# A change to a kernel

A Trainium2 kernel in Tile for eight cores. Each change is traced through the code before it is run; then its result is given, and at the end why.

## The inputs

From the reference program:

~~~python
D_MODEL = 1024
BATCH = 1
SEQ = 1024
DEPTH = 1
D_PLE = 256
D_FF = 2816
MLSTM_HEADS = 4
MLSTM_HEAD_DIM = 128
MLSTM_WIDTH = MLSTM_HEADS * MLSTM_HEAD_DIM
GMLP_HEADS = 4
GMLP_HEAD_DIM = 128
GMLP_WIDTH = GMLP_HEADS * GMLP_HEAD_DIM
MIX_WIDTH = MLSTM_WIDTH + GMLP_WIDTH
CHUNK = 128
CONV_WIDTH = 4
N_NORMS = 8
EPS = 1e-6
IN_COLS = 4 * MLSTM_WIDTH + 2 * MLSTM_HEADS + 2 * GMLP_WIDTH
kernel_name = "hybrid_mlstm_gmlp_macaron_block"
_first_inputs = setup_float32
_narrow_inputs = setup_float32
~~~

The reference program's inputs, by name, type and shape, before any split over the cores:

~~~text
x: bfloat16 [1, 1024, 1024]
p: bfloat16 [1, 1, 1024, 256]
ffn1_gu: bfloat16 [1, 1024, 5632]
ffn1_down: bfloat16 [1, 2816, 1024]
ffn2_gu: bfloat16 [1, 1024, 5632]
ffn2_down: bfloat16 [1, 2816, 1024]
w_in: bfloat16 [1, 1024, 3080]
conv_w: bfloat16 [1, 4, 1024]
conv_b: bfloat16 [1, 1024]
b_if: bfloat16 [1, 8]
mh_norm_g: bfloat16 [1, 512]
gmlp_ln_g: bfloat16 [1, 512]
gmlp_ln_b: bfloat16 [1, 512]
w_spatial: bfloat16 [1, 4, 128, 128]
b_spatial: bfloat16 [1, 4, 128]
w_out: bfloat16 [1, 1024, 1024]
w_ple: bfloat16 [1, 256, 1024]
w_ple_gate: bfloat16 [1, 1024, 1024]
norm_g: bfloat16 [1, 8, 1024]
~~~

## The kernel

This version passes the check below. Parts that the changes do not touch are left out, as marked.

~~~python
import functools
import numpy as np
import ml_dtypes
import concourse.bass as bass
from concourse import mybir
from concourse.kernels.custom_comms.operand import DstId, remote_transfer
from concourse.libnrt import PhysicalAddress, get_dma_mask_from_physical, logical_to_physical_core_id
F32 = mybir.dt.float32
BF = mybir.dt.bfloat16
A = mybir.AluOpType
AF = mybir.ActivationFunctionType
P = 128
EPS = 1e-6
NEG = -1e30
HID = 1408
QK = 128.0 ** -0.5
HALVES = (slice(0, 512), slice(512, 1024))
def input_shard_spec():
    return {"p": (None, None, ("hbm", "core_a", "core_b"), None)}
@functools.cache
def _phys(parity):
    return [logical_to_physical_core_id(c, parity, trn_type="TRN2") for c in range(128)]
def _route(arm, rank):
    me = arm.logical
    ph = _phys(arm.node_id_4 & 1)
    to = ph[me - me % 8 + rank]
    mask = get_dma_mask_from_physical(ph[me], to)
    return DstId(rid=arm.pa.rid, pnc=PhysicalAddress.from_phys(to).pnc), mask
def _tables():
    i = np.arange(P)
    ident = np.eye(P)
    ones = np.ones((P, P))
    upper = (i[:, None] <= i[None, :]).astype(np.float64)
    f32 = np.concatenate([ident, ones, upper], 1).astype(np.float32)
    neg_ts = np.where(i[None, :] > i[:, None], NEG, 0.0)
    bf = np.concatenate([ident, ones, neg_ts], 1).astype(ml_dtypes.bfloat16)
    pair = np.arange(8)[:, None] // 2
    before = np.arange(4)[None, :] < pair
    core = np.concatenate([np.where(before, 0.0, NEG), before * 1.0, (pair == 0) * 1.0, (pair > 0) * 1.0], 1)
    return f32, bf, core.astype(np.float32)
def kernel(tc, ins, outs):
# ... lines 42 to 47 left out
    SYNC = mybir.DependencyInfo(mybir.DependencyClass.Sync, mybir.DependencyReason.DATA)
    with (
        tc.sbuf_pool(name="const", bufs=1) as cp,
        tc.sbuf_pool(name="wts", bufs=1) as wp,
        tc.sbuf_pool(name="act", bufs=1) as ap_,
        tc.sbuf_pool(name="rot", bufs=2) as rp,
        tc.sbuf_pool(name="one", bufs=1) as r1,
        tc.psum_pool(name="ps", bufs=1) as pp,
    ):
        tasks = {}
        V = {}
        E_PE, E_ACT, E_DVE, E_POOL = "pe", "act", "dve", "pool"
        def T(name, eng, dur, deps, fn, alloc=None, free=(), tset=None, net=0.0, at=0.0):
            assert name not in tasks, name
            tasks[name] = dict(name=name, eng=eng, dur=dur, deps=list(deps), fn=fn, alloc=alloc, free=list(free), tset=tset, net=net, at=at, bonus=bonus[0])
        bonus = [0.0]
        BUFS = {"a": 4, "b": 4, "sg_a": 2, "sg_b": 2, "snd_a": 1, "snd_b": 1, "y_a": 1, "y_b": 1, "yg_a": 1, "yg_b": 1}
        def place():
            def hop(a, b):
                return 0.17 if a != b else 0.12 if a == E_DVE else 0.03
            succ = {n: [] for n in tasks}
            for n, t in tasks.items():
# ... lines 70 to 94 left out
            ready = {n for n in tasks if not left[n]}
            index = {n: i for i, n in enumerate(tasks)}
            def earliest(n):
                t = tasks[n]
# ... lines 99 to 142 left out
        def psum(tag, shape, dt=F32):
            return pp.tile(shape, dt, name="bank", tag=f"bank_{tag}", bufs=BUFS[tag])
        def rot(tag, shape, dt, name):
            return (rp if name in ("sg", "dg") else r1).tile(shape, dt, name=name, tag=f"{name}_{tag}")
        recv1 = [ap_.tile([P, 1024], BF, name=f"recv1_{t}") for t in range(2)]
        recv3 = [ap_.tile([P, 1024], BF, name=f"recv3_{t}") for t in range(2)]
        recv5 = ap_.tile([P, 1024], BF, name="recv5")
        halo_in = [ap_.tile([P, 8, 8, 3], BF, name=f"halo_in{t}") for t in range(2)]
        stat_in = [ap_.tile([P, 8, 6], F32, name=f"stat_in{t}") for t in range(2)]
        st_in = [ap_.tile([P, 8, 2, 129], BF, name=f"st_in{t}") for t in range(2)]
        shared = [*recv1, *recv3, recv5, *halo_in, *stat_in, *st_in]
        j_sp = nc.sync.partition_id()
        j_dv = nc.vector.partition_id()
        j_pe = nc.tensor.partition_id()
        j_pl = nc.gpsimd.partition_id()
        jj = j_sp % 2
        seen = cp.tile([P, 16], BF, name="seen")
        nc.vector.memset(seen[:], 0.0)
        seen2 = cp.tile([P, 2], BF, name="seen2")
# ... lines 162 to 164 left out
        rows = cp.tile([P, P], BF, name="rows")
        nc.vector.memset(rows[:], 0.0)
        nc.scalar.dma_start(out=rows[0:64, :], in_=ins["norm_g"][0].rearrange("n (k c) -> (n k) c", c=P))
        cbf = cp.tile([P, 3 * P], BF, name="cbf")
# ... lines 169 to 174 left out
        def load(dst, src, us, limit=0):
            ins_ = nc.sync.dma_start(out=dst, in_=src)
            if limit and len(loads) >= limit:
                tc.add_manual_dep(ins_.ins, loads[-limit].ins.name, SYNC, reason="few loads in flight")
            loads.append(ins_)
            clock[0] += us
            return clock[0] + 0.8
        CH = [(c * 256, 256 if c < 5 else 128) for c in range(6)]
        def load_gu(gu, c, limit=0):
            gv = gu[0].rearrange("(k p) n -> p k n", p=P)
            o, w = CH[c]
            wt = wp.tile([P, 8, 2, w], BF, name=f"gu{c}")
            for s in range(2):
                for ks in (slice(0, 4), slice(4, 8)) if limit else (slice(0, 8),):
                    at = load(wt[:, ks, s, :], gv[:, ks, bass.ds(jj * HID + (s * 2816 + o), w)], 0.95 if limit else 1.6, limit)
            return wt, at
        def load_dn(down, c, limit=0):
            kk = 2 if c < 5 else 1
            wt = wp.tile([P, kk, 1024], BF, name=f"dn{c}")
            dv = down[0, bass.ds(jj * HID + c * 256, kk * P), :].rearrange("(k p) n -> p k n", p=P)
            for k in [slice(i, i + 1) for i in range(kk)] if limit else [slice(0, kk)]:
                at = load(wt[:, k, :], dv[:, k, :], 0.95 if limit else 0.8 * kk, limit)
            return wt, at
        x_sb = [ap_.tile([P, 1024], BF, name=f"x{t}") for t in range(2)]
        def load_x(t):
            return load(x_sb[t][:], ins["x"][0, bass.ds((j_sp // 2) * P + t * 512, P), :], 0.8)
        x_at = [load_x(0)]
        w1 = [load_gu(ins["ffn1_gu"], 0)]
        x_at.append(load_x(1))
        w1.append(load_gu(ins["ffn1_gu"], 1))
        cf = cp.tile([P, 3 * P], F32, name="cf")
        identf, onesf, upperf = (cf[:, i * P:(i + 1) * P] for i in range(3))
        corem = cp.tile([P, 10], F32, name="corem")
        bif = cp.tile([P, 2, 2], BF, name="bif")
        lnb_bc = cp.tile([P, 256], BF, name="lnb_bc")
        bsp = cp.tile([1, 2, P], BF, name="bsp")
        cbr = cp.tile([1, 2, 256], BF, name="cbr")
        wsp = cp.tile([P, 2, P], BF, name="wsp")
        p_sb = cp.tile([P, 256], BF, name="p_sb")
        gbc = {n: cp.tile([P, 1024], BF, name=f"gbc{n}", tag=f"gbc{n % 4}") for n in (1, 3, 5, 7)}
# ... lines 215 to 224 left out
        load(bif[:], ins["b_if"].rearrange("o (g h) -> o g h", g=2)[:, :, bass.ds(jj * 2, 2)].partition_broadcast(P), 0.05)
        load(corem[:], t_core[bass.ds(j_sp, 1), :].partition_broadcast(P), 0.05)
        w1.append(load_gu(ins["ffn1_gu"], 3))
        cf_at = load(cf[:], t_f32[:, :], 0.6)
# ... lines 229 to 235 left out
        w_if = wp.tile([P, 8, 2, 2], BF, name="w_if")
        for s in range(2):
            wif_at = load(w_if[:, :, s, :], wi[:, :, bass.ds(jj * 2 + (2048 + 4 * s), 2)], 0.5, 3)
        w_qk = wp.tile([P, 8, 512], BF, name="wa")
        w_ou = wp.tile([P, 8, 512], BF, name="wb")
        w_vv = wp.tile([P, 8, 512], BF, name="wc")
# ... lines 242 to 247 left out
        w_o = wp.tile([P, 4, 1024], BF, name="w_o")
# ... lines 249 to 256 left out
        w_pl = wp.tile([P, 2, 1024], BF, name="w_pl", tag="wc")
# ... lines 258 to 260 left out
        for h in range(2):
            wt = wp.tile([P, 8, 512], BF, name=("wa", "wb")[h])
            wpg_at.append(load(wt[:], gview[:, :, h * 512:(h + 1) * 512], 3.5, 2))
            w_pg.append(wt)
        neghalf = cp.tile([P, 4], F32, name="neghalf")
        nc.vector.memset(neghalf[:], -0.5)
        euler = cp.tile([P, 16], F32, name="euler")
        nc.vector.memset(euler[:], float(np.e))
        one4 = cp.tile([P, 4], F32, name="one4")
        nc.vector.memset(one4[:], 1.0)
        vt = [ap_.tile([P, 2, 130], BF, name=f"vt{t}") for t in range(2)]
# ... lines 272 to 275 left out
        cols_g = cp.tile([P, 64], F32, name="cols_g")
        nc.vector.tensor_copy(cols_g[:], gT_ps[:])
        def rsqrt_into(r, s):
            nc.gpsimd.tensor_tensor(r, s, neghalf[:, 0:r.shape[-1]], A.pow)
        def exp_small(r, s, n):
            nc.gpsimd.tensor_tensor(r, euler[:, 0:n], s, A.pow)
        def gcol(n):
            return cols_g[:, n * 8:(n + 1) * 8]
# ... lines 284 to 288 left out
        hT1, hT2 = (ap_.tile([P, 11, 2 * P], BF, name=f"hT{i}", tag="hT") for i in (1, 2))
        aT, xnT, fT = ([ap_.tile([P, 8, 3 + P], BF, name=f"{n}{t}", tag=f"T{t}") for t in range(2)] for n in ("aT", "xnT", "fT"))
        eT = ap_.tile([P, 8, 3 + P], BF, name="eT", tag="T0")
        h1 = [ap_.tile([P, 1024], BF, name=f"h1_{t}") for t in range(2)]
        h2 = ap_.tile([P, 2, 1024], BF, name="h2")
        h3 = ap_.tile([P, 1024], BF, name="h3", tag="x0")
        pw = ap_.tile([P, 1024], BF, name="pw", tag="x1")
        cols = cp.tile([P, 20], F32, name="cols")
        cdiag = cp.tile([P, 4, 4, P], BF, name="cdiag")
        mhg, lng = cols[:, 16:18], cols[:, 18:20]
        wsT = cp.tile([P, 2, P], BF, name="wsT")
        Bc = cp.tile([P, 2, P], F32, name="Bc")
        pT = cp.tile([P, 2, P], BF, name="pT")
        fin_sb = ap_.tile([P, 1024], BF, name="fin", tag="h1_0")
        with tc.collective(replica_groups=[list(range(8))], shared_outs=[s[:] for s in shared], sems=28) as cc:
            sems, sent, engines = list(cc.sems), [], set()
            def pair_send(dst, src):
                sem, gone = sems.pop(0), sems.pop()
                sent.append((gone, src))
                for arm in tc.SwitchCoreId([mybir.EngineType.Pool], n=256):
                    to, mask = _route(arm, arm.logical % 8 ^ 1)
                    cc.remote_dma_fused([remote_transfer(dst_ids=[to], dma_engine_mask=mask, remote_sem=sem.sem, src=src, dst=dst)], local_sem=gone)
                    engines.add(mask.bit_count())
                cc.wait_inc(sem, 16, acquire=[dst])
            def sends_done():
                (n,) = engines
                while sent:
                    gone, src = sent.pop(0)
                    cc.wait_inc(gone, n, acquire_for_writing=[src], block_collective=True)
            def broadcast(dst, src, dims):
                sem = sems.pop(0)
                inc = cc.remote_dma_broadcast_einops(dst, src, remote_sem=sem, repeat=f"R p {dims} -> S p R {dims}")
                cc.wait_inc(sem, inc, acquire=[dst])
            def t_rms(pre, tag, src, deps, gain=1.0):
                def square(h):
                    if h == 0:
                        V[pre, "ss"] = rot(tag, [P, 2], F32, "ss_" + pre)
                    junk = rot(tag, [P, 512], BF, "junk")
                    nc.scalar.activation(junk[:], src()[:, HALVES[h]], AF.Square, scale=1 / (32 * gain), accum_out=V[pre, "ss"][:, h:h + 1])
                def total():
                    V[pre, "r"] = r = rot(tag, [P, 2], F32, "r_" + pre)
                    nc.vector.tensor_scalar(r[:, 0:1], V[pre, "ss"][:, 0:1], V[pre, "ss"][:, 1:2], EPS / gain ** 2, A.add, A.add)
                def power():
                    rsqrt_into(V[pre, "r"][:, 1:2], V[pre, "r"][:, 0:1])
                T(pre + "sq0", E_ACT, 0.62, deps[0], lambda: square(0))
                T(pre + "sq1", E_ACT, 0.62, [*deps[1], pre + "sq0"], lambda: square(1))
                T(pre + "sum", E_DVE, 0.13, [pre + "sq0", pre + "sq1"], total)
                T(pre + "pow", E_POOL, 0.52, [pre + "sum"], power)
            def t_normT(pre, tag, src, deps, g, dst):
                t_rms(pre, tag, src, deps)
                def diag():
                    V[pre, "dg"] = rot(tag, [P, P], BF, "dg")
                    nc.vector.tensor_scalar(V[pre, "dg"][:], ident, V[pre, "r"][:, 1:2], None, A.mult)
                def trans(q):
                    V[pre, "ps", q] = ps = psum(tag, [P, 4, P])
                    for k in range(4):
                        kk = q * 4 + k
                        nc.tensor.matmul(ps[:, k, :], lhsT=src()[:, kk * P:(kk + 1) * P], rhs=V[pre, "dg"][:], start=True, stop=True)
                def evac(q):
                    gs = gcol(g)[:, q * 4:(q + 1) * 4].unsqueeze(2).broadcast_to([P, 4, P])
                    nc.vector.tensor_tensor(dst[:, q * 4:(q + 1) * 4, :], V[pre, "ps", q][:], gs, A.mult)
                T(pre + "dg", E_DVE, 0.16, [pre + "pow"], diag)
                for q in range(2):
# ... lines 352 to 354 left out
            def t_post(pre, tag, y, ydeps, g, resid, h_out, y_from, gain):
                t_rms(pre, tag, y, ydeps, gain)
                def gain_(h):
                    if h == 0:
                        V[pre, "yg"] = rot(tag, [P, 1024], BF, "yg")
                    nc.vector.tensor_tensor(V[pre, "yg"][:, HALVES[h]], y()[:, HALVES[h]], gbc[g][:, HALVES[h]], A.mult)
                def add(h):
                    sl = HALVES[h]
                    nc.vector.scalar_tensor_tensor(h_out[:, sl], V[pre, "yg"][:, sl], V[pre, "r"][:, 1:2], resid(sl), A.mult, A.add)
                for h in range(2):
                    T(pre + f"yg{h}", E_DVE, 0.335, [*ydeps[h], *([pre + "yg0"] if h else [])], lambda h=h: gain_(h), alloc=None if h else f"yg_{tag}")
                for h in range(2):
                    T(pre + f"ad{h}", E_DVE, 0.66, [pre + "pow", pre + f"yg{h}"], lambda h=h: add(h), free=[y_from, pre + "yg0"])
                return [[pre + "ad0"], [pre + "ad1"]]
            def t_rows(name, tag, lhs, rhs, nk, h, deps, ats, pieces):
                k0 = 0
                for i, n in enumerate(pieces):
                    def mm(i=i, k0=k0, n=n):
                        if i == 0:
                            V[name] = psum(tag, [P, 512])
                        for k in range(k0, k0 + n):
                            nc.tensor.matmul(V[name][:], lhsT=lhs(k), rhs=rhs(k, h), start=(k == 0), stop=(k == nk - 1))
                    T(name + str(i), E_PE, 0.263 * n, [*deps, *([name + str(i - 1)] if i else [])], mm, alloc=tag if i == 0 else None, at=ats[k0 + n - 1])
                    k0 += n
                return name + str(len(pieces) - 1)
            def t_reduce(pre, tag, lhs, rhs, nk, deps, ats, pieces, recv):
                for h in range(2):
                    last = t_rows(pre + f"mm{h}_", tag, lhs, rhs, nk, h, deps, ats, pieces)
                    sl = HALVES[h]
                    def copy(h=h, sl=sl):
                        if h == 0:
                            V[pre, "snd"] = rot(tag, [P, 1024], BF, "snd")
                        nc.scalar.activation(V[pre, "snd"][:, sl], V[pre + f"mm{h}_"][:], AF.Copy)
                    def send(sl=sl):
                        pair_send(recv[:, sl], V[pre, "snd"][:, sl])
                    def add(h=h, sl=sl):
                        if h == 0:
                            V[pre, "y"] = rot(tag, [P, 1024], BF, "y")
                        nc.vector.tensor_tensor(V[pre, "y"][:, sl], V[pre + f"mm{h}_"][:], recv[:, sl], A.add)
                    T(pre + f"cp{h}", E_ACT, 0.48, [last, *([pre + "cp0"] if h else [])], copy, alloc=None if h else f"snd_{tag}")
                    T(pre + f"sd{h}", E_POOL, 1.0, [pre + f"cp{h}", *([pre + "sd0"] if h else [])], send, net=0.2)
                    T(pre + f"y{h}", E_DVE, 0.6, [pre + f"sd{h}", *([pre + "y0"] if h else [])], add, alloc=None if h else f"y_{tag}", free=[pre + f"mm{h}_0"])
                T(pre + "wt", E_POOL, 0.1, [pre + "y1"], sends_done, free=[pre + "cp0"])
                return lambda: V[pre, "y"], [[pre + "y0"], [pre + "y1"]]
            def t_gu(pre, tag, xT, xdeps, ws, dst):
                out = []
                for u in range(6):
                    n = 2 if u < 5 else 1
                    wt, at = ws[u]
                    name = f"{pre}gu{u}_"
                    parts = [(s, mi) for s in range(2) for mi in range(n)]
                    for i, (s, mi) in enumerate(parts):
                        def mm(i=i, s=s, mi=mi, n=n, wt=wt, name=name):
                            if i == 0:
                                V[name] = psum(tag, [P, 2, n, P])
                            for k in range(8):
                                nc.tensor.matmul(V[name][:, s, mi, :], lhsT=wt[:, k, s, mi * P:(mi + 1) * P], rhs=xT[:, k, 3:3 + P], start=(k == 0), stop=(k == 7))
                        T(name + str(i), E_PE, 0.53, [*xdeps, *([name + str(i - 1)] if i else [])], mm, alloc=tag if i == 0 else None, at=at)
                    def sig(n=n, name=name):
                        V[name, "s"] = sg = rot(tag, [P, 2, P], F32, "sg")
                        nc.scalar.activation(sg[:, 0:n, :], V[name][:, 0], AF.Sigmoid)
                    def mul(n=n, name=name):
                        sg = V[name, "s"]
                        nc.vector.tensor_tensor(sg[:, 0:n, :], sg[:, 0:n, :], V[name][:, 0], A.mult)
                    def mul2(n=n, name=name, u=u):
                        nc.vector.tensor_tensor(dst(2 * u, n), V[name, "s"][:, 0:n, :], V[name][:, 1], A.mult)
                    T(name + "sg", E_ACT, 0.05 + 0.11 * n, [name + str(n - 1)], sig, tset="sig", alloc=f"sg_{tag}")
                    T(name + "m", E_DVE, 0.07 + 0.135 * n, [name + "sg"], mul)
# ... lines 423 to 425 left out
            def c_rows():
                V["rT"] = psum("b", [P, 20], BF)
                nc.tensor.transpose(V["rT"][:], rows[64:84, :], ident[64:84, 64:84])
            T("c_rows", E_PE, 0.07, [], c_rows, alloc="b", at=rows_at)
            T("c_cols", E_DVE, 0.09, ["c_rows"], lambda: nc.vector.tensor_copy(cols[:], V["rT"][:]), free=["c_rows"])
            def c_diag(m):
                for tap in range(4):
                    c = m * 4 + tap
                    nc.gpsimd.tensor_scalar(cdiag[:, m, tap, :], ident, cols[:, c:c + 1], None, A.mult)
            for m in range(4):
                T(f"cdiag{m}", E_POOL, 2.3, ["c_cols"], lambda m=m: c_diag(m))
            def c_ws():
                V["wsT"] = psum("b", [P, 2, P], BF)
                for g in range(2):
                    nc.tensor.transpose(V["wsT"][:, g, :], wsp[:, g, :], ident)
            T("c_ws", E_PE, 0.14, [], c_ws, alloc="b", at=lnb_at)
            T("c_wsT", E_DVE, 0.335, ["c_ws"], lambda: nc.vector.tensor_tensor(wsT[:], V["wsT"][:], upperf.unsqueeze(1).broadcast_to([P, 2, P]), A.mult), free=["c_ws"])
            def c_bc():
                V["Bc"] = psum("b", [P, 2, P])
                for g in range(2):
                    nc.tensor.matmul(V["Bc"][:, g, :], lhsT=lnb_bc[:, g * P:(g + 1) * P], rhs=wsT[:, g, :], start=True, stop=False)
                    nc.tensor.matmul(V["Bc"][:, g, :], lhsT=ones_bf[0:1, :], rhs=bsp[:, g, :], start=False, stop=True)
            T("c_bc", E_PE, 0.5, ["c_wsT"], c_bc, alloc="b")
            T("c_Bc", E_DVE, 0.33, ["c_bc"], lambda: nc.vector.tensor_copy(Bc[:], V["Bc"][:]), free=["c_bc"])
            def dn_rhs(ds):
                return lambda k, h: ds[k // 2][0][:, k % 2, HALVES[h]]
            d1_at = [d1[k // 2][1] for k in range(11)]
            d2_at = [d2[k // 2][1] for k in range(11)]
# ... lines 454 to 456 left out
            for t, tag in ((0, "a"), (1, "b")):
# ... lines 458 to 460 left out
                y, yd = t_reduce(f"r1{tag}", tag, lambda k, t=t: hT1[:, k, t * P:(t + 1) * P], dn_rhs(d1), 11, hd, d1_at, (4, 4, 3), recv1[t])
                ad = t_post(f"p1{tag}", tag, y, yd, 1, lambda sl, t=t: x_res[t][:, sl], h1[t], f"r1{tag}y0", 0.5)
                a_deps.append(t_normT(f"n2{tag}", tag, lambda t=t: h1[t], ad, 2, aT[t][:, :, 3:3 + P]))
            def mixer(t, tag):
                bonus[0] = 12.0 * (t == 0)
                ev = a_deps[t]
                N = lambda n: f"m{tag}{n}"
                a = aT[t][:, :, 3:3 + P]
                tl = {}
                def tile_(shape, name, dt=F32):
                    if name not in tl:
                        tl[name] = ap_.tile(shape, dt, name=f"{name}{t}")
                    return tl[name]
                def D(name, eng, dur, deps, fn, **kw):
                    T(N(name), eng, dur, [d[1:] if d[0] == "!" else N(d) if N(d) in tasks else d for d in deps], fn, **kw)
                def fr(*names):
                    return [N(n) for n in names]
# ... lines 478 to 480 left out
                def f_psg():
                    V[tag, "psg"] = psum(tag, [P, 4])
                    for k in range(8):
                        nc.tensor.matmul(V[tag, "psg"][:], lhsT=a[:, k, :], rhs=w_if[:, k].rearrange("p a b -> p (a b)"), start=(k == 0), stop=(k == 7))
# ... lines 485 to 490 left out
                def f_G():
                    V[tag, "psG"] = ps = psum(tag, [P, 2, P])
                    for h in range(2):
                        nc.tensor.matmul(ps[:, h, :], lhsT=nlf[:, h:h + 1].broadcast_to([P, P]), rhs=upperf, start=(h == 0), stop=False, skip_group_check=True)
                        nc.tensor.matmul(ps[:, h, :], lhsT=li[:, h:h + 1].broadcast_to([P, P]), rhs=identf, start=False, stop=(h == 1), skip_group_check=True)
                D("G", E_PE, 1.07, ["sp"], f_G, alloc=tag)
                def f_psb():
                    V[tag, "psb"] = ps = psum(tag, [P, 3, 2])
                    nc.tensor.matmul(ps[:, 0, :], lhsT=onesf, rhs=nlf[:], start=True, stop=True)
                    nc.tensor.matmul(ps[:, 1, :], lhsT=upperf, rhs=nlf[:], start=True, stop=True)
                    nc.tensor.matmul(ps[:, 2, :], lhsT=upperf, rhs=nlf[:], start=True, stop=False)
                    nc.tensor.matmul(ps[:, 2, :], lhsT=identf, rhs=li, start=False, stop=True)
# ... lines 503 to 506 left out
                def f_nbs():
                    nc.vector.tensor_copy(stat[:, 2:4], V[tag, "psb"][:, 0, :])
                    nc.vector.tensor_copy(stat[:, 6:10], V[tag, "psb"][:, 1:3, :].rearrange("p a b -> p (a b)"))
                D("nbs", E_DVE, 0.14, ["psb"], f_nbs, free=fr("psb"))
                D("U", E_DVE, 0.33, ["G"], lambda: nc.vector.tensor_reduce(stat[:, 0:2], V[tag, "psG"][:], mybir.AxisListType.X, A.max))
                D("kwd", E_DVE, 0.07, ["nbs", "U"], lambda: nc.vector.tensor_tensor(kw_[:], gg, stat[:, 0:2], A.subtract))
                D("kwx", E_POOL, 0.67, ["kwd"], lambda: exp_small(kw_[:], kw_[:], 2))
                def f_G2():
                    for h in range(2):
                        nc.tensor.matmul(V[tag, "psG"][:, h, :], lhsT=ident, rhs=neg_ts, start=False, stop=True, skip_group_check=True)
                D("G2", E_PE, 0.14, ["U"], f_G2)
                ET = tile_([P, 2, P], "ET")
                Ml = tile_([P, 4], "Ml")
                def f_Ml():
                    nc.vector.tensor_reduce(Ml[:, 0:2], V[tag, "psG"][:], mybir.AxisListType.X, A.max)
                    nc.vector.tensor_scalar(Ml[:, 2:4], Ml[:, 0:2], -1.0, None, A.mult)
                D("Ml", E_DVE, 0.53, ["G2"], f_Ml)
                def f_ET():
                    for h in range(2):
                        nc.scalar.activation(ET[:, h, :], V[tag, "psG"][:, h, :], AF.Exp, bias=Ml[:, 2 + h:3 + h])
                D("ET", E_ACT, 0.5, ["Ml"], f_ET, tset="exp", free=fr("G"))
                def f_v(i):
                    if i == 0:
                        V[tag, "psv"] = psum(tag, [P, 512])
                    for k in range(4 * i, 4 * i + 4):
                        nc.tensor.matmul(V[tag, "psv"][:], lhsT=a[:, k, :], rhs=w_vv[:, k, :], start=(k == 0), stop=(k == 7))
# ... lines 533 to 538 left out
                def f_bn():
                    bst = tile_([P, 6], "bst")
                    nc.vector.bn_stats(bst[:], vgf[:])
                    nc.vector.bn_aggr(stat[:, 4:6], bst[:])
                D("bn", E_DVE, 0.54, ["vg"], f_bn)
                D("sbc", E_POOL, 0.3, ["bn", "nbs", "U"], lambda: broadcast(stat_in[t][:], stat[:, 0:6], "f"), net=0.75)
                def f_hs():
                    if t == 0:
                        nc.vector.tensor_scalar(aT[0][:, :, 0:3], halo_in[0][:, bass.ds(prev, 1)].squeeze(1), corem[:, 9:10], None, A.mult)
                    else:
                        hsel = tile_([P, 8, 3], "hsel", BF)
                        nc.vector.tensor_scalar(hsel[:], halo_in[0][:, bass.ds(prev, 1)].squeeze(1), corem[:, 8:9], None, A.mult)
                        nc.vector.scalar_tensor_tensor(aT[1][:, :, 0:3], halo_in[1][:, bass.ds(prev, 1)].squeeze(1), corem[:, 9:10], hsel[:], A.mult, A.add)
                D("hs", E_DVE, 0.14 if t == 0 else 0.42, ["hbc", *(["!mahbc"] if t else [])], f_hs)
                raw = tile_([P, 4, 3 + P], "raw", BF)
                qkT = tile_([P, 4, P], "qkT", BF)
                for s, nm in ((1, "k"), (0, "q")):
                    for m in range(2):
                        def f_mm(s=s, m=m, nm=nm):
                            if m == 0:
                                V[tag, "ps" + nm] = psum(tag, [P, 2, 3 + P])
                            for k in range(8):
                                nc.tensor.matmul(V[tag, "ps" + nm][:, m, :], lhsT=w_qk[:, k, ((1 - s) * 2 + m) * P:((1 - s) * 2 + m + 1) * P], rhs=aT[t][:, k, :], start=(k == 0), stop=(k == 7))
                        D(f"{nm}{m}", E_PE, 0.54, ["hs"] if m == 0 else [f"{nm}0"], f_mm, alloc=tag if m == 0 else None, at=win_at[2 if s else 3])
                    if nm == "k":
                        D("kr", E_DVE, 0.338, ["k1"], lambda: nc.vector.tensor_copy(raw[:, 2:4, :], V[tag, "psk"][:]), free=fr("k0"))
                    else:
                        D("qr", E_ACT, 0.3, ["q1"], lambda: nc.scalar.activation(raw[:, 0:2, :], V[tag, "psq"][:], AF.Copy), free=fr("q0"))
                    def f_conv(s=s, nm=nm):
                        V[tag, "pc" + nm] = psc = psum(tag, [P, 2, P])
                        for m in range(2):
                            for tap in range(4):
                                nc.tensor.matmul(psc[:, m, :], lhsT=cdiag[:, s * 2 + m, tap, :], rhs=raw[:, s * 2 + m, tap:tap + P], start=(tap == 0), stop=False)
                            nc.tensor.matmul(psc[:, m, :], lhsT=cbr[:, s, m * P:(m + 1) * P], rhs=ones_bf[0:1, :], start=False, stop=True)
                    D(nm + "c", E_PE, 0.99, [nm + "r", "cdiag0", "cdiag1", "cdiag2", "cdiag3"], f_conv, alloc=tag)
                    def f_sig(nm=nm):
                        V[tag, "s" + nm] = rot(tag, [P, 2, P], F32, "sg")
                        nc.scalar.activation(V[tag, "s" + nm][:], V[tag, "pc" + nm][:], AF.Sigmoid)
                    D(nm + "s", E_ACT, 0.27, [nm + "c"], f_sig, tset="sig", alloc=f"sg_{tag}")
                    D(nm + "m", E_DVE, 0.335, [nm + "s"], lambda s=s, nm=nm: nc.vector.tensor_tensor(qkT[:, s * 2:s * 2 + 2, :], V[tag, "s" + nm][:], V[tag, "pc" + nm][:], A.mult), free=fr(nm + "c", nm + "s"))
                def f_kt():
                    V[tag, "pskt"] = psum(tag, [P, 2, P], BF)
                    for h in range(2):
                        nc.tensor.transpose(V[tag, "pskt"][:, h, :], qkT[:, 2 + h, :], ident)
                D("kt", E_PE, 0.14, ["km"], f_kt, alloc=tag)
                ke = tile_([P, 2, P], "ke", BF)
                def f_ke():
                    for h in range(2):
                        nc.vector.tensor_scalar(ke[:, h, :], V[tag, "pskt"][:, h, :], kw_[:, h:h + 1], QK, A.mult, A.mult)
                D("ke", E_DVE, 0.39, ["kt", "kwx"], f_ke, free=fr("kt"))
                def f_sa():
                    V[tag, "psa"] = psum(tag, [P, 2, 129])
                    for h in range(2):
                        nc.tensor.matmul(V[tag, "psa"][:, h, :], lhsT=ke[:, h, :], rhs=vt[t][:, h, 0:129], start=True, stop=True)
# ... lines 593 to 596 left out
                def f_S():
                    V[tag, "psS"] = psum(tag, [P, 2, P])
                    for h in range(2):
                        nc.tensor.matmul(V[tag, "psS"][:, h, :], lhsT=qkT[:, h, :], rhs=qkT[:, 2 + h, :], start=True, stop=True)
# ... lines 601 to 603 left out
                def f_Pt():
                    V[tag, "psP"] = psum(tag, [P, 2, P], BF)
                    for h in range(2):
                        nc.tensor.transpose(V[tag, "psP"][:, h, :], Pts[:, h, :], ident)
                D("Pt", E_PE, 0.14, ["Pts"], f_Pt, alloc=tag)
                PT = tile_([P, 2, P], "PT", BF)
                D("PT", E_ACT, 0.27, ["Pt"], lambda: nc.scalar.activation(PT[:], V[tag, "psP"][:], AF.Copy), free=fr("Pt"))
                def f_I():
                    V[tag, "psI"] = psum(tag, [P, 2, 129])
                    for h in range(2):
                        nc.tensor.matmul(V[tag, "psI"][:, h, :], lhsT=PT[:, h, :], rhs=vt[t][:, h, 0:129], start=True, stop=True)
# ... lines 615 to 620 left out
                UA = tile_([P, 2], "UA")
# ... lines 622 to 625 left out
                def f_w():
                    sv = stat_in[t][:].rearrange("p (q w) f -> p w f q", w=2)
                    nc.vector.tensor_copy(st[:], sv[:, bass.ds(par, 1), 0:4, :].squeeze(1))
                    if t == 0:
                        nc.vector.memset(cum[:, :, 0:1], 0.0)
                    else:
                        nc.vector.tensor_copy(cum[:, :, 0:1], V["cum"][:, :, 4:5])
                    for h in range(2):
                        nc.vector.tensor_tensor_scan(cum[:, h, 1:5], one4[:], st[:, 2 + h, :], 0.0 if t == 0 else V["cum"][:, h, 4:5], A.mult, A.add)
                    nc.vector.tensor_tensor(uu[:], st[:, 0:2, :], cum[:, :, 0:4], A.add)
                    nc.vector.tensor_tensor(wq, uu[:], negm, A.add)
                    nc.vector.tensor_reduce(mx[:, 0, :], wq, mybir.AxisListType.X, A.max)
                    if t == 0:
                        nc.vector.tensor_scalar(mx[:, 0, :], mx[:, 0, :], 0.0, None, A.max)
                        nc.vector.tensor_reduce(UA[:], uu[:], mybir.AxisListType.X, A.max)
                    nc.vector.tensor_tensor(wq, wq, mx[:, 0, :].unsqueeze(2).broadcast_to([P, 2, 4]), A.subtract)
                    if t == 0:
                        nc.vector.tensor_scalar(UA[:], UA[:], 0.0, None, A.max)
                        nc.vector.tensor_tensor(wA, uu[:], UA[:].unsqueeze(2).broadcast_to([P, 2, 4]), A.subtract)
                        V.update(cum=cum, UA=UA)
                D("w", E_DVE, 1.65 - 0.35 * t, ["sbc", *(["!maw"] if t else [])], f_w)
                def f_w2():
                    own = cum[:, :, bass.ds(pair, 1)].squeeze(2)
                    nc.vector.tensor_tensor(alpha, mx[:, 0, :], own, A.subtract)
                    if t == 1:
                        nc.vector.tensor_tensor(alpha0, V["UA"][:], own, A.subtract)
                    nc.vector.tensor_tensor(mx[:, 1, :], alpha, Ml[:, 0:2], A.max)
                    if t == 1:
                        nc.vector.tensor_tensor(mx[:, 1, :], mx[:, 1, :], alpha0, A.max)
                    nc.vector.tensor_tensor(alpha, alpha, mx[:, 1, :], A.subtract)
                    nc.vector.tensor_tensor(beta, Ml[:, 0:2], mx[:, 1, :], A.subtract)
                    nc.vector.tensor_tensor(em, nb_, mx[:, 1, :], A.subtract)
                    if t == 1:
                        nc.vector.tensor_tensor(alpha0, alpha0, mx[:, 1, :], A.subtract)
                D("w2", E_DVE, 0.7 + 0.3 * t, ["w", "Ml"], f_w2)
                def f_ex():
                    if t == 0:
                        nc.scalar.activation(ex[:, 0:22], ex[:, 0:22], AF.Exp)
                    else:
                        nc.scalar.activation(wq, wq, AF.Exp)
                        nc.scalar.activation(ex[:, 16:24], ex[:, 16:24], AF.Exp)
                D("ex", E_ACT, 0.11 + 0.25 * t, ["w2"], f_ex, tset="exp")
                tmpI = tile_([P, 2, 129], "tmpI")
                def f_tmpI():
                    for h in range(2):
                        nc.scalar.activation(tmpI[:, h, :], V[tag, "psI"][:, h, :], AF.Copy, scale=beta[:, h:h + 1])
                D("tmpI", E_ACT, 0.5, ["I", "ex"], f_tmpI, free=fr("I"))
                gO = tile_([P, 2, P], "gO", BF)
                gU = tile_([P, 2, P], "gU", BF)
                for i, nm in enumerate("ou"):
                    for m in range(2):
                        def f_ou(i=i, m=m, nm=nm):
                            if m == 0:
                                V[tag, "ps" + nm] = psum(tag, [P, 2, P])
                            for k in range(8):
                                nc.tensor.matmul(V[tag, "ps" + nm][:, m, :], lhsT=w_ou[:, k, (2 * i + m) * P:(2 * i + m + 1) * P], rhs=a[:, k, :], start=(k == 0), stop=(k == 7))
                        D(f"{nm}{m}", E_PE, 0.53, ev if m == 0 else [nm + "0"], f_ou, alloc=tag if m == 0 else None, at=win_at[4 + i])
                D("os", E_ACT, 0.27, ["o1"], lambda: nc.scalar.activation(gO[:], V[tag, "pso"][:], AF.Sigmoid), tset="sig", free=fr("o0"))
                D("ue", E_ACT, 0.27, ["u1"], lambda: nc.scalar.activation(gU[:], V[tag, "psu"][:], AF.Erf, scale=0.5 ** 0.5), tset="sig")
                D("um", E_DVE, 0.335, ["ue"], lambda: nc.vector.scalar_tensor_tensor(gU[:], gU[:], 1.0, V[tag, "psu"][:], A.add, A.mult), free=fr("u0"))
                ln = tile_([P, 4], "ln")
                def f_ln():
                    lp = stat_in[t][:].rearrange("p (q w) f -> p q w f", w=2)[:, bass.ds(pair, 1), bass.ds(1 - par, 1), 4:6].squeeze(1).squeeze(1)
                    nc.vector.tensor_tensor(ln[:, 0:2], stat[:, 4:6], lp, A.add)
                    nc.vector.tensor_scalar(ln[:, 0:2], ln[:, 0:2], 0.5, None, A.mult)
                    nc.vector.tensor_tensor(ln[:, 2:3], stat[:, 4:5], lp[:, 0:1], A.subtract)
                    nc.vector.tensor_tensor(ln[:, 2:3], ln[:, 2:3], ln[:, 2:3], A.mult)
                    nc.vector.tensor_scalar(ln[:, 2:3], ln[:, 2:3], 0.25, 4 * EPS, A.mult, A.add)
                    nc.vector.tensor_tensor(ln[:, 1:2], ln[:, 1:2], ln[:, 2:3], A.add)
                D("ln", E_DVE, 0.93, ["sbc"], f_ln)
                D("lnr", E_POOL, 0.52, ["ln"], lambda: rsqrt_into(ln[:, 3:4], ln[:, 1:2]))
                zt = tile_([P, 256], "zt", BF)
                D("zt", E_DVE, 0.32, ["lnr"], lambda: nc.vector.tensor_scalar(zt[:], vgf[:], ln[:, 0:1], ln[:, 3:4], A.subtract, A.mult))
                mixT = tile_([P, 4, P], "mixT", BF)
                tz = tile_([P, 2, P], "tz")
                def f_z():
                    V[tag, "psz"] = psum(tag, [P, 2, P])
                    for h in range(2):
                        nc.tensor.matmul(V[tag, "psz"][:, h, :], lhsT=zt[:, h * P:(h + 1) * P], rhs=wsT[:, h, :], start=True, stop=True)
                D("z", E_PE, 0.14, ["zt", "c_wsT"], f_z, alloc=tag)
                def f_tz():
                    for h in range(2):
                        nc.vector.scalar_tensor_tensor(tz[:, h, :], V[tag, "psz"][:, h, :], lng[:, h:h + 1], Bc[:, h, :], A.mult, A.add)
                D("tz", E_DVE, 0.53, ["z", "c_Bc"], f_tz, free=fr("z"))
                D("mx2", E_DVE, 0.335, ["tz", "um"], lambda: nc.vector.scalar_tensor_tensor(mixT[:, 2:4, :], tz[:], 0.5, gU[:], A.mult, A.mult))
                sb = st_in[t][:].rearrange("p (q w) h f -> p q w h f", w=2)
                num = tile_([P, 2, 129], "num")
                nums = tile_([P, 2, P], "nums", BF)
                dn = tile_([P, 8], "dn")
                cw = tile_([P, 2, 3, 129], "cw", BF)
                def f_cw(h, q, eng):
                    src, w = sb[:, q, bass.ds(par, 1), h, :].squeeze(1), wq[:, h, q:q + 1]
                    nc.vector.tensor_scalar(cw[:, h, q, :], src, w, None, A.mult)
                for h in range(2):
                    for q in range(3):
                        D(f"cw{h}{q}", E_DVE, 0.165, ["stb", "ex"], lambda h=h, q=q: f_cw(h, q, "dve"))
                if t == 1:
                    def f_XA():
                        V[tag, "psXA"] = psum(tag, [P, 2, 129])
                        for h in range(2):
                            for q in range(4):
                                nc.tensor.matmul(V[tag, "psXA"][:, h, :], lhsT=qkT[:, h, :], rhs=V["cA"][:, h, q, :], start=(q == 0), stop=(q == 3))
                    D("XA", E_PE, 0.8, ["qm", "I"] + [f"!macA{h}{q}" for h in range(2) for q in range(4)], f_XA, alloc=tag)
                    for h in range(2):
                        D(f"nuA{h}", E_DVE, 0.26, ["XA", "tmpI"], lambda h=h: nc.vector.scalar_tensor_tensor(tmpI[:, h, :], V[tag, "psXA"][:, h, :], alpha0[:, h:h + 1], tmpI[:, h, :], A.mult, A.add), free=fr("XA"))
                def f_X(h):
                    if h == 0:
                        V[tag, "psX"] = psum(tag, [P, 2, 129])
                    for q in range(3):
                        nc.tensor.matmul(V[tag, "psX"][:, h, :], lhsT=qkT[:, h, :], rhs=cw[:, h, q, :], start=(q == 0), stop=(q == 2))
                for h in range(2):
                    D(f"X{h}", E_PE, 0.32, [f"cw{h}{q}" for q in range(3)] + ["qm", "I", *(["X0"] if h else [])], lambda h=h: f_X(h), alloc=tag if h == 0 else None)
                for h in range(2):
                    D(f"num{h}", E_DVE, 0.26, [f"X{h}", "tmpI"] if t == 0 else [f"X{h}", f"nuA{h}"], lambda h=h: nc.vector.scalar_tensor_tensor(num[:, h, :], V[tag, "psX"][:, h, :], alpha[:, h:h + 1], tmpI[:, h, :], A.mult, A.add), free=fr("X0"))
                    D(f"nsq{h}", E_ACT, 0.29, [f"num{h}"], lambda h=h: nc.scalar.activation(nums[:, h, :], num[:, h, 0:128], AF.Square, accum_out=dn[:, 6 + h:7 + h]))
                d_ = dn[:, 0:2]
                def f_dn():
                    nc.vector.scalar_tensor_tensor(d_, num[:, :, 128], -1.0, num[:, :, 128], A.mult, A.max)
                    nc.vector.tensor_tensor(d_, d_, em, A.max)
                    nc.vector.tensor_tensor(d_, d_, d_, A.mult)
                    nc.vector.tensor_scalar(d_, d_, EPS, None, A.mult)
                D("dn", E_DVE, 0.66, ["num0", "num1"], f_dn)
                D("dn2", E_DVE, 0.07, ["dn", "nsq0", "nsq1"], lambda: nc.vector.scalar_tensor_tensor(dn[:, 2:4], dn[:, 6:8], 1.0 / P, d_, A.mult, A.add))
                D("hr", E_POOL, 0.67, ["dn2"], lambda: rsqrt_into(dn[:, 4:6], dn[:, 2:4]))
                nb = tile_([P, 2, P], "nb", BF)
                def f_nb():
                    for h in range(2):
                        nc.vector.tensor_scalar(nb[:, h, :], num[:, h, 0:128], dn[:, 4 + h:5 + h], None, A.mult)
                D("nb", E_DVE, 0.39, ["hr"], f_nb)
                def f_H():
                    V[tag, "psH"] = psum(tag, [P, 2, P])
                    for h in range(2):
                        nc.tensor.matmul(V[tag, "psH"][:, h, :], lhsT=nb[:, h, :], rhs=ident, start=True, stop=True)
                D("H", E_PE, 0.14, ["nb"], f_H, alloc=tag)
                def f_mx():
                    for h in range(2):
                        nc.vector.scalar_tensor_tensor(mixT[:, h, :], V[tag, "psH"][:, h, :], mhg[:, h:h + 1], gO[:, h, :], A.mult, A.mult)
                D("mx0", E_DVE, 0.53, ["H", "os"], f_mx, free=fr("H"))
                if t == 0:
                    bonus[0] = -8.0
                    cA = V["cA"] = tile_([P, 2, 4, 129], "cA", BF)
                    def f_cA(h, q):
                        nc.gpsimd.tensor_scalar(cA[:, h, q, :], sb[:, q, bass.ds(par_pl, 1), h, :].squeeze(1), wA[:, h, q:q + 1], None, A.mult)
                    for h in range(2):
                        for q in range(4):
                            D(f"cA{h}{q}", E_POOL, 0.58, ["ex", "stb"], lambda h=h, q=q: f_cA(h, q))
                    bonus[0] = 12.0
                y, yd = t_reduce(N("o_"), tag, lambda k: mixT[:, k, :], lambda k, h: w_o[:, k, HALVES[h]], 4, [N("mx0"), N("mx2")], [wo_at] * 4, (4,), recv3[t])
                ad = t_post(N("P_"), tag, y, yd, 3, lambda sl: h1[t][:, sl], h2[:, t], N("o_y0"), 1.0)
                return t_normT(N("N_"), tag, lambda: h2[:, t], ad, 4, fT[t][:, :, 3:3 + P])
            f_deps = [mixer(0, "a"), mixer(1, "b")]
            bonus[0] = 0.0
            h_deps = []
            for t, tag in ((0, "a"), (1, "b")):
                h_deps += t_gu(f"f2{tag}", tag, fT[t], f_deps[t], w2, lambda m0, n, t=t: hT2[:, m0:m0 + n, t * P:(t + 1) * P])
            def c_pT():
                V["pT"] = psum("b", [P, 2, P], BF)
                for k in range(2):
                    nc.tensor.transpose(V["pT"][:, k, :], p_sb[:, k * P:(k + 1) * P], ident)
            T("c_p", E_PE, 0.14, ["f2agu3_0"], c_pT, alloc="b", at=p_at)
            T("c_pT", E_DVE, 0.2, ["c_p"], lambda: nc.vector.tensor_copy(pT[:], V["pT"][:]), free=["c_p"])
            for h, sl in enumerate(HALVES):
                last = t_rows(f"pw{h}_", "b", lambda k: pT[:, k, :], lambda k, h: w_pl[:, k, HALVES[h]], 2, h, ["c_pT", "mbv1", "n2bev1"], [wpl_at] * 2, (2,))
                T(f"pwc{h}", E_DVE, 0.6, [last], lambda h=h, sl=sl: nc.vector.tensor_copy(pw[:, sl], V[f"pw{h}_"][:]), free=[f"pw{h}_0"])
            jt = j_pe % 2
            off_o, off_m = (1 - jt) * P, jt * P
            for h, sl in enumerate(HALVES):
                last = t_rows(f"dno{h}_", "a", lambda k: hT2[:, k, bass.ds(off_o, P)], dn_rhs(d2), 11, h, h_deps, d2_at, (11,))
                def copy(h=h, sl=sl):
                    if h == 0:
                        V["snd5"] = rot("a", [P, 1024], BF, "snd")
                    nc.scalar.activation(V["snd5"][:, sl], V[f"dno{h}_"][:], AF.Copy)
                T(f"dnoc{h}", E_ACT, 0.48, [last, *(["dnoc0"] if h else [])], copy, alloc=None if h else "snd_a", free=[f"dno{h}_0"])
                T(f"dnos{h}", E_POOL, 1.0, [f"dnoc{h}"], lambda sl=sl: pair_send(recv5[:, sl], V["snd5"][:, sl]), net=0.2)
            for h, sl in enumerate(HALVES):
                last = t_rows(f"dnm{h}_", "a", lambda k: hT2[:, k, bass.ds(off_m, P)], dn_rhs(d2), 11, h, [*h_deps, "dno1_0"], d2_at, (11,))
                def add(h=h, sl=sl):
                    if h == 0:
                        V["y5"] = rot("a", [P, 1024], BF, "y")
                    nc.vector.tensor_tensor(V["y5"][:, sl], V[f"dnm{h}_"][:], recv5[:, sl], A.add)
                T(f"y5{h}", E_DVE, 0.6, [last, f"dnos{h}", *(["y50"] if h else [])], add, alloc=None if h else "y_a", free=[f"dnm{h}_0"])
            T("dnowt", E_POOL, 0.1, ["y51"], sends_done, free=["dnoc0"])
            ad = t_post("p5", "a", lambda: V["y5"], [["y50"], ["y51"]], 5, lambda sl: h2[:, bass.ds(par, 1), sl].squeeze(1), h3, "y50", 0.5)
            ev = t_normT("n6", "a", lambda: h3, ad, 6, eT[:, :, 3:3 + P])
            for h, sl in enumerate(HALVES):
                last = t_rows(f"pg{h}_", "a", lambda k: eT[:, k, 3:3 + P], lambda k, h: w_pg[h][:, k, :], 8, h, ev, [wpg_at[h]] * 8, (8,))
                def gsig(h=h):
                    V["th", h] = rot("ab"[h], [P, 512], BF, "junk")
                    nc.scalar.activation(V["th", h][:], V[f"pg{h}_"][:], AF.Sigmoid)
                def gmul(h=h, sl=sl):
                    if h == 0:
                        V["y7"] = rot("b", [P, 1024], BF, "y")
                    nc.vector.tensor_tensor(V["y7"][:, sl], V["th", h][:], pw[:, sl], A.mult)
                T(f"pgs{h}", E_ACT, 0.48, [last], gsig, tset="sig", free=[f"pg{h}_0"])
                T(f"y7{h}", E_DVE, 0.335, [f"pgs{h}", f"pwc{h}", *(["y70"] if h else [])], gmul, alloc=None if h else "y_b")
            t_post("p7", "b", lambda: V["y7"], [["y70"], ["y71"]], 7, lambda sl: h3[:, sl], fin_sb, "y70", 1.0)
            order, start = place()
            globals()["_PLACED"] = (order, start, tasks)
            with tc.manual_schedule(engines={mybir.EngineType.PE, mybir.EngineType.Activation, mybir.EngineType.DVE, mybir.EngineType.Pool}):
                for n in order:
                    if "_MARK" in globals():
                        _MARK(nc, n)
                    tasks[n]["fn"]()
                if "_MARK" in globals():
                    _MARK(nc, None)
        every = [wp.tile([P, 8, 512], BF, name=f"every{h}", tag=f"gu{h}") for h in range(2)]
        with tc.collective(replica_groups=[list(range(8))], shared_outs=[e[:] for e in every], sems=2) as cc:
            for h, sl in enumerate(HALVES):
                inc = cc.remote_dma_broadcast_einops(every[h][:], fin_sb[:, sl], remote_sem=cc.sems[h], repeat="R p f -> S p R f")
                cc.wait_inc(cc.sems[h], inc, acquire=[every[h][:]])
        ov = out[0].rearrange("(j k p) f -> p k j f", p=P, j=2)
        for h, sl in enumerate(HALVES):
            for j in range(2):
                nc.sync.dma_start(out=ov[:, :, j, sl], in_=every[h][:].rearrange("p (k j) f -> p k j f", j=2)[:, :, j, :])
~~~

## The check

Each version is built for the chip and then run in the instruction-level simulator with its race detector on. The run must end, and the outputs must be finite and agree with the reference within bounds. A version can fail by a data race, a semaphore race, a deadlock, NaN or inf, wrong values, a read of memory that it has not written, or a refusal by the build. The simulator fills memory that was never written with NaN and refuses most reads of bytes that still belong to an earlier tile. Tile gives a tile its slot at its first write; tiles of one tag take their slots in the order in which the code first writes them, while other ready work may be reordered; a deadlock over slots is found when the kernel is built. The race detector takes semaphore waits and drains, with what follows from them, as order. Queue order serves between TensorE's matmuls and transposes, except in the row-tile case below; on another engine it does not order a compute instruction's write after an earlier compute instruction's read, whatever the distance. It also counts as data races, when nothing orders them, two engines on one PSUM bank and 32-partition quadrant, reads included; two matmuls from different row tiles of one tiling mode into one bank and quadrant; and two Pool instructions in which different Q7 cores both read or both write the same 16 partitions, the cores being counted from each operand's start partition. A wait on an engine's compute instruction covers its earlier compute instructions. Most reads of SBUF or PSUM bytes last written under another tensor's name are refused, padding included.

## Change 1, to the kernel above

~~~diff
--- before.py
+++ after.py
@@ -828,12 +828,22 @@
                     tasks[n]["fn"]()
                 if "_MARK" in globals():
                     _MARK(nc, None)
-        every = [wp.tile([P, 8, 512], BF, name=f"every{h}", tag=f"gu{h}") for h in range(2)]
-        with tc.collective(replica_groups=[list(range(8))], shared_outs=[e[:] for e in every], sems=2) as cc:
+        every = [wp.tile([P, 7, 512], BF, name=f"every{h}", tag=f"gu{h}") for h in range(2)]
+        with tc.collective(replica_groups=[list(range(8))], shared_outs=[e[:] for e in every], sems=4) as cc:
+            cc.wait_entry_barrier(synchronizes=[e[:] for e in every])
             for h, sl in enumerate(HALVES):
-                inc = cc.remote_dma_broadcast_einops(every[h][:], fin_sb[:, sl], remote_sem=cc.sems[h], repeat="R p f -> S p R f")
-                cc.wait_inc(cc.sems[h], inc, acquire=[every[h][:]])
-        ov = out[0].rearrange("(j k p) f -> p k j f", p=P, j=2)
-        for h, sl in enumerate(HALVES):
-            for j in range(2):
-                nc.sync.dma_start(out=ov[:, :, j, sl], in_=every[h][:].rearrange("p (k j) f -> p k j f", j=2)[:, :, j, :])
+                for arm in tc.SwitchCoreId([mybir.EngineType.Pool], n=256):
+                    me = arm.logical % 8
+                    if me == 0:
+                        ph = _phys(arm.node_id_4 & 1)[arm.logical:arm.logical + 8]
+                        n = sum(get_dma_mask_from_physical(other, ph[0]).bit_count() for other in ph[1:])
+                        cc.wait_inc(cc.sems[h], n, acquire=[every[h][:]])
+                    else:
+                        to, mask = _route(arm, 0)
+                        dst = every[h][:, me // 2 + 4 * (me % 2) - 1, :]
+                        cc.remote_dma_fused([remote_transfer(dst_ids=[to], dma_engine_mask=mask, remote_sem=cc.sems[h].sem, src=fin_sb[:, sl], dst=dst)])
+        ov = out[0].rearrange("(c p) f -> p c f", p=P)
+        with tc.If(j_sp == 0):
+            for h, sl in enumerate(HALVES):
+                nc.sync.dma_start(out=ov[:, 0, sl], in_=fin_sb[:, sl])
+                nc.sync.dma_start(out=ov[:, 1:8, sl], in_=every[h][:])
~~~

### Trace

1. The hunk, in order.
 - `every` shrinks from `[P, 8, 512]` to `[P, 7, 512]`, with tags `gu0` and `gu1` unchanged.
 - `sems=2` becomes `sems=4`; only `cc.sems[0]` and `cc.sems[1]` are named.
 - `cc.wait_entry_barrier(synchronizes=...)` is new.
 - The broadcast is replaced by a Pool `SwitchCoreId`. Arm rank 0 waits for `n`; ranks 1 to 7 send `fin_sb[:, sl]` into one slot of rank 0's `every[h]`.
 - `ov` becomes `"(c p) f -> p c f"`.
 - The output DMAs move under `tc.If(j_sp == 0)`: chunk 0 from `fin_sb`, chunks 1 to 7 from `every`.

2. Space and slots. An `every` tile takes 7 x 512 x 2 = 7168 bytes per partition. `gu0` holds `[P, 8, 2, 256]` in BF, which is 8192 bytes. The new tile fits the old slot, and nothing grows.

3. Does each rank hit its own slot? The index is `me // 2 + 4 * (me % 2) - 1`.
 - Rank 1: 0 + 4 - 1 = 3. Rank 2: 1 + 0 - 1 = 0. Rank 3: 1 + 4 - 1 = 4. Rank 4: 1.
 - Rank 5: 2 + 4 - 1 = 5. Rank 6: 2. Rank 7: 3 + 4 - 1 = 6.
 - The set is {0, 1, 2, 3, 4, 5, 6}: each once, none negative, none at 7. No two senders write the same bytes, and all seven slots are filled before a full read.

4. Do the slots land at the right rows? The old view was `"(j k p) f -> p k j f"` with j=2, so rank r = 2k + j owned rows j*512 + k*128. In the new view, chunk c starts at row 128c, so rank r needs c = 4*(r % 2) + r // 2. Slot s goes to `ov[:, 1 + s]`, and s + 1 equals that expression. Rank 0 has c = 0 and is stored from `fin_sb` by `ov[:, 0, sl]`. This also agrees with `load_x`, whose rows are `(j_sp // 2) * P + t * 512`. Halves h = 0 and 1 use the same `sl` on both sides. The order is right.

5. Shapes and memories. The send has source `[P, 512]` BF and destination `[P, 512]` BF, SBUF to SBUF. The store has `ov[:, 1:8, sl]` of `[P, 7, 512]` against `every[h][:]` of `[P, 7, 512]`. The partition is dim 0 on each SBUF side, as the Trainium skill's SBUF page demands. No PSUM is touched. The dtype pairing of `out` with a BF source is as in the replaced stores.

6. Can a remote write reach rank 0 while its `gu0` or `gu1` bytes are still being read? Those tags held FFN weights, and a sender may run ahead of rank 0. The line `cc.wait_entry_barrier(synchronizes=[e[:] for e in every])` stands before both sends and names both destinations. It therefore orders each send after rank 0's entry, at which its earlier readers of those slots are to be finished. Closed by that line.

7. Does `fin_sb` hold its values when Pool sends? Its halves are written by the DVE tasks `p7ad0` and `p7ad1` in the manual schedule. The send reads `fin_sb[:, sl]` under the tile's own name, so the DVE-to-Pool dependency is tracked. The SP store of `fin_sb` likewise depends on those adds.

8. The count. Rank 0 waits once per half for `n`, a sum over `ph[1:]` of mask bit counts. That is seven senders, each with the mask for its own route to `ph[0]`; the sender obtains the same mask from `_route(arm, 0)`, source `ph[me]`, target `ph[0]`. The sets match: `ph` is sliced `[arm.logical:arm.logical + 8]` at a multiple of 8, and the sender uses `me - me % 8 + 0`.

9. Does the count disagree with the passing constant? `pair_send` declares 16 remotely, but `sends_done` waits for `mask.bit_count()` locally. If the pair mask has 16 bits, the two agree, each engine posting one increment. The Trainium skill's DMA page says that each participating engine's last descriptor is a strongly ordered +1, and that a wait for less than the full total proves nothing about the data. The new wait takes the total over all seven sends, so no subset can satisfy it, provided a remote semaphore gets one increment per engine. If a narrower mask were topped up to 16, the wait would be met early. The printed lines do not show the mask widths, so this stays a residual risk.

10. Do the two halves share a semaphore? No: half 0 uses `cc.sems[0]`, half 1 `cc.sems[1]`. The two extra semaphores are unused by name. A fast sender's half 1 cannot fill half 0's wait.

11. Can it deadlock? Ranks 1 to 7 wait only for the entry barrier and their own `fin_sb`; rank 0 sends nothing and waits for two totals. No sender waits for rank 0 after the barrier, so there is no cycle. Waiting inside an arm is new: `pair_send` waits outside its switch. How repeated arms account for one semaphore is builder behaviour not printed.

12. The missing `local_sem`. In `pair_send` it protects `snd` from reuse. Here `fin_sb` is not written again, since the kernel's only later accesses are stores that read it. No local write-after-read needs that semaphore.

13. The read of `every` on rank 0 is issued on SP, after Pool's `wait_inc(..., acquire=[every[h][:]])`; the acquire makes the store depend on that wait. On ranks 1 to 7 nothing acquires `every`, and its reads sit under `tc.If(j_sp == 0)`, so unwritten bytes are not read there.

14. Which `out` is compared? Ranks 1 to 7 no longer write theirs. Before, all eight ranks wrote the whole result without mutual order, so each `out` is apparently a copy. Whether the check looks at one copy or all is not settled by the printed lines. If it looks at every copy, NaN fill would show on ranks 1 to 7.

15. Weighing. No certain fault was found. The riskiest new access is rank 0's store of `every[h]` after a many-sender wait; it is closed by `cc.wait_inc(cc.sems[h], n, acquire=[every[h][:]])`, whose masks match the senders'. The leftover risks are unwritten copies of `out` on the other ranks, remote increments that differ from mask bits, and a wait inside an arm. The forecast is a pass, with moderate confidence.

Verdict before the run: it passes the check (chance of passing: 60 in 100).

### Result

The version passed the check.

## Why change 1 passed

A near version read memory that it had not written, or went out of bounds:

~~~text
concourse.bass_interp.WorkerFailure: Worker process crashed during simulation: 2 (exit code 1), 3 (exit code 1), 4 (exit code 1), 5 (exit code 1), 6 (exit code 1), 7 (exit code 1), 8 (exit code 1)
Worker 2 raised RuntimeError: Attempt to read data for sbuf tensor every0_4746 (id: 266) accessed memory that's potentially conflicting with
- gu0_226 (line 186, id: 52)
(The other workers' errors are in this exception's `raised`, and on stderr.)
~~~

From that version to this one:

~~~diff
--- before.py
+++ after.py
@@ -844,5 +844,6 @@
                         cc.remote_dma_fused([remote_transfer(dst_ids=[to], dma_engine_mask=mask, remote_sem=cc.sems[h].sem, src=fin_sb[:, sl], dst=dst)])
         ov = out[0].rearrange("(c p) f -> p c f", p=P)
-        for h, sl in enumerate(HALVES):
-            nc.sync.dma_start(out=ov[:, 0, sl], in_=fin_sb[:, sl])
-            nc.sync.dma_start(out=ov[:, 1:8, sl], in_=every[h][:])
+        with tc.If(j_sp == 0):
+            for h, sl in enumerate(HALVES):
+                nc.sync.dma_start(out=ov[:, 0, sl], in_=fin_sb[:, sl])
+                nc.sync.dma_start(out=ov[:, 1:8, sl], in_=every[h][:])
~~~

The weak place is the read of `every` on the ranks that receive nothing. Only the arm with `me == 0` declares `cc.wait_inc(cc.sems[h], n, acquire=[every[h][:]])`; on ranks 1 to 7 no send and no local write puts data under that name, so the slot's bytes still belong to the FFN weight tile.

The near version ran both stores on every core. Its message names workers 2 to 8 as crashed, seven of eight, and worker 2 reading `every0_4746` over `gu0_226`; the only statement that reads that tile is `nc.sync.dma_start(out=ov[:, 1:8, sl], in_=every[h][:])`. The line `with tc.If(j_sp == 0):` keeps that read on rank 0. The rule, that most reads of SBUF or PSUM bytes last written under another tensor's name are refused, is the check's own and the message shows it.

On rank 0 all seven slots arrive: the index gives 3, 0, 4, 1, 5, 2, 6 for ranks 1 to 7. The store after the join depends on the announced `n`, the sum of the bit counts of the seven senders' masks, and `cc.wait_entry_barrier`, to judge by its name, holds back sends into slots still holding weights. The run passing also shows that ranks 1 to 7 need not store.

On a chip. No chip run of this version is shown, and a pass in the simulator leaves that open.

The trace in hindsight. The forecast was right. Step 13 decided it: reads of `every` on ranks 1 to 7 "sit under `tc.If(j_sp == 0)`". Step 11 is false in "waits for two totals": the default `cc.wait_inc` executes nothing and holds no engine; rank 0's later accesses to `every[h]` wait. Step 13's "after Pool's `wait_inc`" has the same fault, as the wait falls on the store. So have step 1's "Arm rank 0 waits for `n`", step 8's "Rank 0 waits once per half" and step 11's "Waiting inside an arm is new": the line in the arm only declares the count, as the one in `pair_send` does outside its switch. Recounts of steps 2, 3, 4 and 8 hold: 7168 bytes against 8192, slots 0 to 6 once each, chunk equal to slot plus 1, matching masks.

The pass settles the doubts of step 9 (mask widths), step 11 (a count declared inside an arm) and step 14 (unwritten copies of `out`) for the simulator. Step 6 rested on the meaning of `synchronizes=`, whose body is not printed.

To carry over. When a broadcast to all cores becomes a gather to one, check that every read of the gathered tile is confined to the core that receives it, since on the others the slot still holds the earlier tile of that tag.
